# A change to a kernel

A Trainium2 kernel in raw Bass. Each change is traced through the code before it is run; then its result is given, and at the end why.

## The inputs

From the reference program:

~~~python
D_MODEL = 1024
BATCH = 1
SEQ = 512
DEPTH = 2
GRID_W = 64
CTX_LEN = 256
HEAD_DIM = 64
ROPE_BASE = 10000.0
EPS = 1e-6
NEG_INF = -1e30
ATTN_SCALE = HEAD_DIM ** -0.5
Q_BLOCK = 128
CHUNK = 128
A_GROUPS = 4
A_GROUP_DIM = 128
A_WIDTH = A_GROUPS * A_GROUP_DIM
B_HEADS = 4
B_QK_WIDTH = 2 * B_HEADS * HEAD_DIM
B_V_DIM = 2 * HEAD_DIM
B_V_WIDTH = B_HEADS * B_V_DIM
KV_START = 2 * A_WIDTH + B_QK_WIDTH
EVEN_IN = 2 * A_WIDTH + 2 * B_QK_WIDTH + B_V_WIDTH
EVEN_OUT = A_WIDTH + B_V_WIDTH
C_HEADS = 16
C_KV_HEADS = 4
C_GROUP = C_HEADS // C_KV_HEADS
WINDOW = 128
C_Q_WIDTH = C_HEADS * HEAD_DIM
C_KV_WIDTH = C_KV_HEADS * HEAD_DIM
C_IN = C_Q_WIDTH + 2 * C_KV_WIDTH
FFN_HIDDEN = ((8 * D_MODEL + 3 * 256 - 1) // (3 * 256)) * 256
N_EVEN = (DEPTH + 1) // 2
N_ODD = DEPTH // 2
ALPHA = (2 * DEPTH) ** 0.25
BETA = (8 * DEPTH) ** -0.25
LN_EPS = 1e-6
D_FF = ((math.ceil(8 * D_MODEL / 3) + 255) // 256) * 256
RWKV_HEAD = 64
D_A = 3 * D_MODEL // 4
H_A = D_A // RWKV_HEAD
def setup_inputs(seed=0):
    out = dict(first_inputs(seed))
    for name, value in second_inputs(seed + 1).items():
        if name != "x":
            out[name + "_2"] = value
    return out
def setup_inputs(seed=0):
    import zlib
    import numpy as np
    out = dict(_drawn_inputs(seed))
    spreads = {}
    factors = {'norm1_g': 8.0,
     'norm2_g': 6.718,
     'sgu_b': 3.604,
     'diff_lq1': 200.0,
     'diff_lk1': 4.423,
     'diff_lq2': 4.447,
     'diff_subln_g': 8.0,
     'odd_sink': 8.0,
     'final_g': 2.812,
     'ctx_2': 14.806,
     'ada_b_2': 5.44,
     'ev_w2_2': 8.0,
     'ev_a0_2': 8.0,
     'ev_a2_2': 6.339,
     'ev_k_k_2': 170.932,
     'ev_k_a_2': 6.936,
     'ev_r_k_2': 3.054,
     'ev_lnx_g_2': 200.0,
     'ev_lnx_b_2': 200.0,
     'ev_pool_scale_2': 37.187,
     'od_rpb_2': 64.0}
    for name, (base, spread) in spreads.items():
        noise = np.random.default_rng([zlib.crc32(name.encode()), seed]).standard_normal(out[name].shape)
        drawn = base * np.exp(spread * noise) if base else spread * noise
        out[name] = __import__('jax').numpy.asarray(drawn.astype(out[name].dtype))
    for name, factor in factors.items():
        out[name] = (out[name] * factor).astype(out[name].dtype)
    return out
~~~

## The kernel

This version passes the check below. Parts that the changes do not touch are left out, as marked.

~~~python
import math
from contextlib import ExitStack
import concourse.bass as bass
from concourse import mybir
F32 = mybir.dt.float32
F32R = mybir.dt.float32r
ALU = mybir.AluOpType
ACT = mybir.ActivationFunctionType
AX = mybir.AxisListType
P = 128
D = 1024
KC = D // P
LAT, CTX = 512, 256
TOK = LAT + CTX
HEAD = 64
# ... lines 16 to 18 left out
HALF = FC // 2
SIDE = 4
# ... lines 21 to 25 left out
LAM_INIT = 0.8 - 0.6 * math.exp(-0.3 * 0)
SCALE = HEAD ** -0.5
RC = 64
NCH = TOK // RC
# ... lines 30 to 46 left out
ROWCOL = {"lam": 0, "sink": 256, "sgu_b": 272}
NROWS = 784
class Stage:
    def __init__(self, k, name):
        self.k, self.name = k, name
# ... lines 52 to 65 left out
    def sb(self, name, shape, dtype=F32):
        return self.k.tmp.enter_context(self.k.nc.sbuf_tensor(f"{self.name}_{self.k.stage_no}_{name}", shape, dtype))
# ... lines 68 to 75 left out
class Feed:
    def __init__(self, k, plan, ring, name):
        self.plan, self.at = plan, 0
        self.ring = ring
        self.landed = [k.nc.alloc_semaphore(f"{name}_landed{s}") for s in range(RING)]
        self.used = [k.nc.alloc_semaphore(f"{name}_used{s}") for s in range(RING)]
        base = [0] * RING
        self.base = []
        for _, n, pattern in plan:
            self.base.append(list(base))
            for slot, *_ in pattern:
                base[slot] += n
# ... lines 88 to 90 left out
        before = self.base[stage][slot] + sum(1 for e in pattern[:j] if e[0] == slot)
        return slot, before, sum(1 for e in pattern if e[0] == slot)
    def issue(self, sp, stage, i, ahead=None, only=None):
        for j, (slot, src, mul, off) in enumerate(self.plan[stage][2]):
# ... lines 95 to 103 left out
            sp.dma_start(self.ring[:, slot, 0:w], t).then_inc(self.landed[slot], 16)
    def program(self, sp, side=None):
        s = self.at
        n = self.plan[s][1]
        self.issue(sp, s, 0, ahead=False)
# ... lines 109 to 120 left out
        slot, before, per = self.count(self.at, j)
# ... lines 122 to 125 left out
    def wait_done(self, eng, i, j):
        slot, before, per = self.count(self.at, j)
        eng.wait_ge(self.used[slot], per * i + before + 1)
class Split:
    def __init__(self, k, st, slots, width=KC * P):
        self.k, self.slots = k, slots
        self.high = st.sb("high", [P, slots, width], F32R)
        self.low = st.sb("low", [P, slots, width], F32R)
        self.products, self.high_ready = st.sem("products"), st.sem("high_ready")
    def start(self, pe):
        pe.sem_inc(self.products, self.slots)
    def entry(self, i, j, base):
        return len(self.k.feed.plan[self.k.feed.at][2]) * i + base + j
    def write_high(self, act, i, j, base=0):
        feed = self.k.feed
        slot, before, per = feed.count(feed.at, j)
        w = feed.plan[feed.at][2][j][1].shape[2]
        act.wait_ge(feed.landed[slot], 16 * per * i + 16 * (before + 1))
        act.wait_ge(self.products, self.entry(i, j, base) + 1)
        act.activation(self.high[:, j % self.slots, 0:w], feed.ring[:, slot, 0:w], ACT.Copy).then_inc(self.high_ready, 1)
    def write_low(self, pool, i, j, base=0):
        feed = self.k.feed
        slot, before, per = feed.count(feed.at, j)
        w = feed.plan[feed.at][2][j][1].shape[2]
        pool.wait_ge(self.high_ready, self.entry(i, j, base) + 1)
        pool.tensor_tensor(self.low[:, j % self.slots, 0:w], feed.ring[:, slot, 0:w],
                           self.high[:, j % self.slots, 0:w].bitcast(F32), ALU.subtract).then_inc(feed.used[slot], 1)
    def wait(self, pe, i, j):
        feed = self.k.feed
        slot, before, per = feed.count(feed.at, j)
        pe.wait_ge(feed.used[slot], per * i + before + 1)
        return j % self.slots
    def wait_done(self, eng, i, j, base=0):
        eng.wait_ge(self.products, self.entry(i, j, base) + 1 + self.slots)
    def products_of(self, pe, dst, weights, values, first=True, last=True):
# ... lines 161 to 164 left out
class ModulationProducts:
    def __init__(self, k, st, names):
        self.k, self.names = k, names
        self.vec = st.sb("mod_vec", [P, KC, 32])
        self.pick4, self.pick = st.sb("mod_pick4", [P, 4, 2]), st.sb("mod_pick", [P, 2])
        self.zeroed, self.vec_ready = st.sem("mod_zeroed"), st.sem("mod_vec_ready")
        self.pick_landed, self.pick_ready = st.sem("mod_pick_landed"), st.sem("mod_pick_ready")
    def load(self, sp):
        picked = self.k.io["ident"].rearrange("p (q r) -> p q r", q=4)[:, :, 0:2]
        sp.dma_start(self.pick4[:, :, :], picked).then_inc(self.pick_landed, 16)
    def scalar(self, act):
        act.wait_ge(self.zeroed, 1)
        for s, name in enumerate(self.names):
            ins = act.activation(self.vec[:, :, s], col(self.k, name, 0, KC), ACT.Silu)
        ins.then_inc(self.vec_ready, 1)
    def vector(self, dve):
        dve.memset(self.vec[:, :, :], 0.0).then_inc(self.zeroed, 1)
        dve.wait_ge(self.pick_landed, 16)
        for q in (0, 2):
            dve.tensor_tensor(self.pick4[:, q, :], self.pick4[:, q, :], self.pick4[:, q + 1, :], ALU.add)
        dve.drain()
        dve.tensor_tensor(self.pick[:, :], self.pick4[:, 0, :], self.pick4[:, 2, :], ALU.add).then_inc(self.pick_ready, 1)
    def product(self, pe, acc, c, weights):
        q = c % 4
        return pe.matmul(acc[32 * q:32 * q + 32, :], self.vec[:, c, :], weights, start=c < 4, stop=c >= 4)
# ... lines 190 to 209 stand in the diff
            side.done(mm, j)
    def copy(self, dve, i, group):
        self.k.side.wait_done(dve, i, 3)
# ... lines 213 to 218 stand in the diff
            pe.wait_ge(self.products.pick_ready, 1)
# ... lines 220 to 230 stand in the diff
    pass
def program(nc, io, out):
    k = K()
    k.nc = nc
    k.io = io
    k.stage_no = 0
    with ExitStack() as ctx:
        def sb(name, shape):
            return ctx.enter_context(nc.sbuf_tensor(name, shape, F32))
        k.h = sb("h", [P, KC, TOK])
        k.ring = sb("ring", [P, RING, SLOT])
        k.small = sb("small", [P, NSMALL])
        k.mod, k.mod_next = sb("mod_even", [P, 6 * KC, 2]), sb("mod_odd", [P, 6 * KC, 2])
        k.ones = sb("ones", [P, P])
        k.eps = sb("eps", [P, 2])
        k.ps = ctx.enter_context(nc.psum_tensor("ps", [P, 8, 512], F32))
# ... lines 247 to 254 left out
        k.feed = Feed(k, weight_plan(io), k.ring, "weights")
        k.side = Feed(k, side_plan(io), None, "side")
        first = max(s.num for s in k.side.used) + 1
        k.sem_pools = [range(first, first + 58), range(first + 58, first + 116)]
        k.padded = nc.dram_tensor("padded_bias", (16 * DR, PADW), F32).ap()
        k.saved_h = nc.dram_tensor("saved_h", (P, KC, TOK), F32).ap()
# ... lines 261 to 267 stand in the diff
            project_in(k, "diff_in", DIFF_WORK, 5, TOK, rope=True)
        with ExitStack() as k.tmp:
            diff_attention(k)
        project_out(k, TOK, 2, True)
        with channel_mixer(k):
            feed_forward(k, TOK, 5, True, lambda st: rms_stream(k, st, TOK, "ffn", 0), ("c", "cc"), col(k, "ada_b", 48, 48))
# ... lines 274 to 304 left out
class mixer:
    def __init__(self, k, split, mo_tokens, qkv=None, lora=False):
        self.k, self.split, self.mo_tokens, self.qkv, self.lora = k, split, mo_tokens, qkv, lora
    def __enter__(self):
# ... lines 309 to 317 left out
        if self.lora:
            wide = lambda name: k.mo_stack.enter_context(k.nc.sbuf_tensor(f"{name}{k.stage_no}", [P, 2, TOK], F32R))
            k.lora = (wide("lora_high"), wide("lora_low"), k.mo_stack.enter_context(k.nc.sbuf_tensor(f"lora_gate{k.stage_no}", [P, TOK], F32)))
# ... lines 321 to 325 left out
class channel_mixer(mixer):
    def __init__(self, k):
        self.k = k
# ... lines 329 to 342 left out
                  [("v", [20, 21, 22, 23], 4)] + NEIGHBOUR_FEATURES[11:16])
LORA_ORDER = (3, 4, 0, 1, 2)
# ... lines 345 to 351 stand in the diff
        return [part for h in range(2) for part in (
# ... lines 353 to 356 left out
    return [
        ada(io["ada0"]),
# ... lines 359 to 366 left out
        ("neighbour", 1, [(j % RING, nw, 0, tile) for j, tile in enumerate(entry_tiles(NEIGHBOUR_WORK))]),
# ... lines 368 to 374 stand in the diff
    a = COL[name][0] + at
    return k.small[:, a:a + n]
def region(k, r, n=TOK):
    return k.psf[:, 1024 * r:1024 * r + n]
def load_inputs(k):
    with Stage(k, "load") as st:
# ... lines 381 to 391 left out
def store(k, out):
    with Stage(k, "store") as st:
        @st.block.sync
# ... lines 395 to 408 stand in the diff
        @st.block.sync
        def _(sp):
            products.load(sp)
# ... lines 412 to 423 left out
        def _(pe):
            def turn(g):
                pe.wait_ge(rows_copied, g + 1)
                for n in range(4):
                    mm = products.turn(pe, outs, 8 * g + 2 * n, rows[:, g % 2, :], n)
                mm.then_inc(turned, 1)
            pe.wait_ge(products.vec_ready, 1)
            for g in range(GROUPS):
                if g >= 2:
                    pe.wait_ge(rows_copied, g - 1)
                for j in range(RING):
                    slot = feed.wait(pe, g, j)
                    for c_ in range(KC):
                        mm = products.product(pe, acc[:, g % 2, j * P:(j + 1) * P], c_, k.ring[:, slot, c_ * P:(c_ + 1) * P])
                    feed.done(mm, j)
                if g == 1:
# ... lines 440 to 448 stand in the diff
        def _(dve):
            products.vector(dve)
            for g in range(GROUPS):
                feed.wait_done(dve, g, RING - 1)
# ... lines 453 to 465 stand in the diff
                 zeros[0:120, 0:PADW].unsqueeze(1).to_broadcast([120, 2, PADW])).then_inc(k.bias_sem, 16)
# ... lines 467 to 479 left out
        mm = pe.matmul(k.ps[32 * i:32 * i + 32, bank, 0:q], k.ones[:, 0:32], values[:, q * i:q * (i + 1)], start=first, stop=last)
    return mm
class StreamSums:
    def __init__(self, k, st, tokens, bank, updated, base, squares=None):
        self.k, self.tokens, self.bank, self.updated, self.base, self.sq = k, tokens, bank, updated, base, squares
        self.squared, self.summed = st.sem("stream_squared"), st.sem("stream_summed")
    def scalar(self, act, c):
        act.wait_ge(self.updated, self.base + c + 1)
        if c >= len(self.sq):
            act.wait_ge(self.summed, c - len(self.sq) + 1)
        act.activation(self.sq[c % len(self.sq)], self.k.h[:, c, 0:self.tokens], ACT.Square).then_inc(self.squared, 1)
    def tensor(self, pe, c):
        if self.sq:
            pe.wait_ge(self.squared, c + 1)
            values = self.sq[c % len(self.sq)]
        else:
            pe.wait_ge(self.updated, self.base + c + 1)
            values = self.k.h[:, c, 0:self.tokens]
        quarter_sums(self.k, pe, self.bank, values, self.tokens // 4, c == 0, c == KC - 1).then_inc(self.summed, 1)
class TokenSums:
    def __init__(self, k, st, tokens):
        self.k, self.n, self.q = k, tokens, tokens // 4
        self.pick, self.picks_ready = st.sb("pick", [P, 4, P], F32R), st.sem("picks_ready")
        self.factor = st.sb("factor", [P, self.q])
        self.high, self.low = st.sb("factor_high", [P, self.q], F32R), st.sb("factor_low", [P, self.q], F32R)
    def build(self, act):
        act.activation(self.pick[:, :, :], self.k.ones[:, :].unsqueeze(1).to_broadcast([P, 4, P]), ACT.Copy, scale=0.0)
        act.drain()
        for i in range(4):
            rows = slice(32 * i, 32 * i + 32)
# ... lines 510 to 531 left out
class NormedStream:
    def __init__(self, k, st, tokens, scale_at, shift_at, gain, offset=None, kept=False, context=False, by_columns=False,
# ... lines 534 to 538 left out
        self.sums = None if rooted else TokenSums(k, st, self.normed)
        self.sq = st.sb("norm_sq", [P, 4, TOK]) if squares is None else squares
        self.gains, self.shifts = st.sb("norm_gains", [P, KC, 2]), st.sb("norm_shifts", [P, KC, 2])
        self.bank, self.root = bank, region(k, r, self.normed)
# ... lines 543 to 556 left out
    def load(self, sp):
        if self.context:
            sp.dma_start(self.k.h[:, :, LAT:TOK], self.k.io["ctx2"]).then_inc(self.landed, 16)
# ... lines 560 to 566 left out
    def gpsimd(self, pool, only=None):
        k, n = self.k, self.tokens
        for c in self.by_pool if only is None else (only,):
            pool.wait_ge(self.high_ready, c + 1)
            pool.tensor_tensor(k.hn[1][:, c, 0:n], self.sq[:, c % 4, 0:n], k.hn[0][:, c, 0:n].bitcast(F32),
                               ALU.subtract).then_inc(self.low_pool, 1)
    def tensor(self, pe):
        n = self.normed
        if self.offset is not None:
            pe.wait_ge(self.mean_split, 1)
            self.sums.spread(pe, self.root).then_inc(self.mean_spread, 1)
            for c in range(KC):
                pe.wait_ge(self.squared, c + 1)
                self.sums.add(pe, self.bank, self.sq[:, c % 4, 0:n], c == 0, c == KC - 1).then_inc(self.summed, 1)
        pe.wait_ge(self.split_ready, 1)
        self.sums.spread(pe, self.root).then_inc(self.spread, 1)
# ... lines 583 to 589 left out
    def scalar(self, act):
        if self.offset is not None:
            self.sums.build(act)
            self.squares(act)
        self.roots(act)
        if self.offset is None:
            self.sums.build(act)
# ... lines 597 to 599 left out
    def high(self, act, chunks=range(KC)):
        k = self.k
        for c in chunks:
# ... lines 603 to 605 left out
            for a, b, s in spans(self.tokens):
# ... lines 607 to 609 left out
                if self.by_columns and a == 0:
                    grid, groups = dst.rearrange("p (j r c) -> p j r c", r=8, c=8), by_groups(src)
# ... lines 612 to 646 left out
        n, sums = self.normed, self.sums
# ... lines 648 to 652 left out
    def vector(self, dve, weights=None):
        if self.offset is not None:
            self.centre(dve)
            dve.wait_ge(self.summed, KC)
        if self.rooted:
            self.prepare(dve)
        else:
            self.factor(dve, self.prepare)
        if weights:
            weights()
        self.apply(dve)
    def factor(self, dve, meanwhile=None):
        sums = self.sums
# ... lines 666 to 752 left out
        sums = TokenSums(k, st, tokens)
# ... lines 754 to 799 left out
def tile_products(k, pe, i, j, dst, src, tokens, split=None, chunks=range(KC), first=True, last=True):
# ... lines 801 to 827 left out
        mm = split.products_of(pe, dst, (src[0][:, c, ts], src[1][:, c, ts]),
                               (split.high[:, slots, cols], split.low[:, slots, cols]), c == 0, c == KC - 1)
# ... lines 830 to 837 left out
        sums = StreamSums(k, st, tokens, 6, updated, 0, [sq[:, 0, :], sq[:, 1, :]] if squares else None)
# ... lines 839 to 911 left out
def feed_forward(k, tokens, gate_at, squares, stream, next_c=None, next_bias=None):
    feed, side = k.feed, k.side
    FIRST, UP, DOWN = 2, 4 * (HALF // 2), 8
    with ExitStack() as k.tmp, Stage(k, "feed") as st:
# ... lines 916 to 924 left out
        if next_c:
            side.ring = st.sb("side_ring", [P, SIDE, KC * P])
            sm = SideModulation(k, st, next_c)
        sums = StreamSums(k, st, tokens, 4, y_free, 10, [gate] if squares else None)
# ... lines 929 to 962 left out
        def _(pe):
            split.start(pe)
            for h in range(2):
# ... lines 966 to 1002 left out
                mm.then_inc(split.products, 1)
# ... lines 1004 to 1012 left out
        def _(act):
            act.sem_inc(gated, 1)
            for h in range(2):
                (first, e), (up, e1), (down, e2) = sections(h)
                def store_high(n):
                    act.wait_ge(multiplied, n + (HALF * h + 2))
                    act.activation(hid[0][:, bass.ds(n, 1), :].rearrange("p a t -> p (a t)"), whole,
                                   ACT.Copy).then_inc(hid_high_ready, 1)
# ... lines 1021 to 1054 left out
        def _(dve):
            dve.sem_inc(multiplied, 1)
            dve.sem_inc(y_free, 2)
            for h in range(2):
                (first, e), (up, e1), (down, e2) = sections(h)
                def chunk(i, p, n, eb):
# ... lines 1061 to 1065 left out
                    dve.tensor_tensor(hid[1][:, bass.ds(n, 1), :].rearrange("p a t -> p (a t)"), whole, high,
                                      ALU.subtract).then_inc(hid_low_ready, 1)
# ... lines 1068 to 1090 left out
                else:
                    for n in range(DOWN):
# ... lines 1093 to 1099 stand in the diff
            side.at = side_base + 4
    if next_c:
        k.mod, k.mod_next = k.mod_next, k.mod
def constants(k, st, *names):
    return [st.sb(n, list(k.io[n].shape)) for n in names]
def project_in(k, name, work, slots, q_tokens, rope=False, more=None, stream=None):
    feed = k.feed
    T = TOK // P
    entries, at = [], 0
# ... lines 1109 to 1113 left out
    with ExitStack() as k.tmp, Stage(k, name) as st:
# ... lines 1115 to 1117 left out
        if rope:
            rot, cos, sin = constants(k, st, "rot", "cos", "sin")
            tmp = st.sb("rope_tmp", [P, LAT])
            landed, turned, roped = st.sem("constants_landed"), st.sem("turned"), st.sem("roped")
# ... lines 1122 to 1144 left out
        def _(pe):
            def turn(f):
                if f == 0:
                    pe.wait_ge(landed, 48)
                pe.wait_ge(feature_copied, f + 1)
                if f >= 2:
                    pe.wait_ge(roped, f - 1)
                dst, _, _ = place(features[f])
                pe.matmul(turned_bank(f), rot[:, :], dst[:, 0:LAT], start=True, stop=True).then_inc(turned, 1)
# ... lines 1154 to 1158 left out
            for n, (kind, tiles, _) in enumerate(work):
                if kind == "v":
# ... lines 1161 to 1163 left out
                    for t in range(T):
# ... lines 1165 to 1170 left out
                        else:
                            mm.then_inc(split.products, len(tiles))
# ... lines 1173 to 1185 left out
        def _(act):
# ... lines 1187 to 1196 left out
            groups = 0
            for n, (kind, tiles, first) in enumerate(work):
                last = entries[n] + len(tiles) - 1
                if kind == "v":
                    if norm and norm.kept and not groups:
                        act.wait_ge(norm.keep_done, 1)
                    for t in range(T):
                        if t < T - 1:
                            act.wait_ge(values_done, groups * (T - 1) + t + 1)
                        else:
                            split.wait_done(act, 0, last)
                        bank = 4 + (groups * T + t) % 2
                        act.activation(k.v[:, t, P * first:P * (first + len(tiles))], k.ps[:, bank, 0:P * len(tiles)],
                                       ACT.Copy).then_inc(values_copied, 1)
                    groups += 1
                    refill(n)
                else:
# ... lines 1214 to 1219 left out
                    act.activation(dst[:, 0:tokens], src, ACT.Copy, scale=scale).then_inc(feature_copied, 1)
# ... lines 1221 to 1240 left out
class PairAttention:
    def __init__(self, k, st, steps, width, lead):
        self.k, self.steps, self.lead = k, steps, lead
        self.narrow = width <= 512
        self.ident, self.ident_landed = st.sb("ident", [P, P]), st.sem("ident_landed")
        self.scores = st.sb("scores", [P, 2, lead + width])
        self.probs = st.sb("probs", [P, 2, 2, lead + width])
        self.turned = st.sb("turned", [P, 2, 2, P * max(len(step["blocks"]) for step in steps)])
        self.least = st.sb("least", [P, 2, 2])
        self.negmax = st.sb("negmax", [P, 2, 2])
        self.sums = st.sb("sums", [P, 2, 2])
# ... lines 1252 to 1256 left out
        self.values_done, self.out_read = st.sem("values_done"), st.sem("out_read")
    def load(self, sp):
        sp.dma_start(self.ident[:, :], self.k.io["ident"]).then_inc(self.ident_landed, 16)
# ... lines 1260 to 1266 left out
    def tensor(self, pe):
        k, steps = self.k, self.steps
        before = 2 if self.narrow else 1
        def scores(n):
# ... lines 1271 to 1273 left out
            for at, (a, b, key) in enumerate(step["parts"]):
                for s in range(2):
                    rows = slice(64 * s, 64 * s + 64)
# ... lines 1277 to 1279 left out
        def turn(n, s):
            pe.wait_ge(self.probs_ready[s], n + 1)
            if self.narrow and n:
                pe.wait_ge(self.turned_ready, 2 * (n - 1) + s + 1)
            elif not self.narrow and (n or s):
                pe.wait_ge(self.turned_ready, 2 * n + s)
            for b, at in enumerate(steps[n]["blocks"]):
                block = self.probs[:, n % 2, s, self.lead + at:self.lead + at + P]
                mm = pe.transpose(self.turn_area(n, s)[:, b * P:(b + 1) * P], block, self.ident[:, :])
            mm.then_inc(self.turn_done, 1)
# ... lines 1290 to 1325 left out
    def weigh(self, dve, n):
        for s in range(2):
            dve.wait_ge(self.exp_done, 2 * n + s + 1)
            dve.reciprocal(self.recip[:, n % 2, s:s + 1], self.sums[:, n % 2, s:s + 1]).then_inc(self.recip_ready, 1)
        dve.drain()
        probs = self.probs[:, n % 2, 0, self.lead:self.lead + self.steps[n]["n"]]
        dve.tensor_scalar(probs, probs, self.recip[:, n % 2, 0:1], None, ALU.mult).then_inc(self.probs_ready[0], 1)
# ... lines 1333 to 1336 left out
    def scalar(self, act):
# ... lines 1338 to 1345 left out
        def copy(n, s):
# ... lines 1347 to 1350 left out
            act.activation(self.turned[:, n % 2, s, 0:P * len(steps[n]["blocks"])], area, ACT.Copy).then_inc(self.turned_ready, 1)
# ... lines 1352 to 1360 left out
    def put_out(self, dve, pair, by_columns=False):
        dve.wait_ge(self.values_done, 4 * pair + 4)
        dst, src = self.k.mo[:, pair, :], self.out(pair)
        if by_columns:
            dst, src = by_groups(dst), src.rearrange("p (j r c) -> p j r c", r=8, c=8)
        dve.tensor_copy(dst, src).then_inc(self.out_read, 1)
def gating_mlp(k):
    nc, feed = k.nc, k.feed
    T, G = TOK // P, 4
    with Stage(k, "gating") as st:
# ... lines 1371 to 1374 left out
        rows = st.sb("rows", [P, NROWS])
# ... lines 1376 to 1385 left out
        def _(sp):
            sp.dma_start(wst[:, :, :], k.io["sgu_wt"]).then_inc(landed, 16)
            sp.dma_start(rows[:, :], k.io["rows"].partition_broadcast(P)).then_inc(landed, 16)
# ... lines 1389 to 1400 left out
        def _(pe):
# ... lines 1402 to 1405 left out
            def mix(g):
                pe.wait_ge(normed, g + 1)
                if g >= 2:
                    pe.wait_ge(done, g - 1)
                for t in range(T):
                    mm = pe.matmul(region(k, MIX_REGION[g])[:, t * P:(t + 1) * P], v[:, t, g * P:(g + 1) * P], wst[:, g, :],
                                   start=True, stop=True)
                mm.then_inc(mixed, 1)
# ... lines 1414 to 1421 left out
            pe.sem_inc(split.products, 4)
# ... lines 1423 to 1431 left out
        def _(act):
# ... lines 1433 to 1451 left out
            act.activation(rstd[:, :, :], mv[:, :, :, 1], ACT.Sqrt, bias=k.eps[:, 0:1]).then_inc(root_ready, 1)
# ... lines 1453 to 1455 left out
        def _(dve):
# ... lines 1457 to 1468 left out
            for g in range(G):
                for t in range(T):
                    part = v[:, t, g * P:(g + 1) * P]
# ... lines 1472 to 1474 left out
            for g in range(G):
                dve.wait_ge(mixed, g + 1)
                bias = rows[:, ROWCOL["sgu_b"] + g * P:ROWCOL["sgu_b"] + (g + 1) * P]
                mo = k.mo[:, g, :]
                dve.tensor_tensor(mo.rearrange("p (t c) -> p t c", t=T), region(k, MIX_REGION[g]).rearrange("p (t c) -> p t c", t=T),
                                  bias.unsqueeze(1).to_broadcast([P, T, P]), ALU.add)
# ... lines 1481 to 1483 left out
    feed.at += 1
# ... lines 1485 to 1491 stand in the diff
        junk = st.sb("junk", [P, HEAD])
# ... lines 1493 to 1495 left out
        turned = st.sb("turned", [P, 2, TOK])
        negmax = st.sb("negmax", [P, 2, 2])
        sums, ratio = st.sb("sums", [P, 2, N]), st.sb("ratio", [P, 2, 2])
        o, osq = st.sb("o", [P, N, P]), st.sb("osq", [P, T, P])
        squares, scale = st.sb("squares", [P, N]), st.sb("scale", [P, N])
        dots_ready, lam_exp, lam_ready = st.sem("dots_ready"), st.sem("lam_exp"), st.sem("lam_ready")
        scores_done, max_ready, exp_done = st.sem("scores_done"), st.sem("max_ready"), st.sem("exp_done")
        mixed_ready, turn_done, turned_ready = st.sem("mixed_ready"), st.sem("turn_done"), st.sem("turned_ready")
# ... lines 1504 to 1509 stand in the diff
                keys = [(0, 512), (512, 768)] if t < LAT // P else [(512, 768)]
                units.append(dict(h=h, t=t, keys=keys, off=keys[0][0], n=TOK - keys[0][0]))
        @st.block.sync
# ... lines 1513 to 1518 stand in the diff
            for h in range(H):
                pool.wait_ge(out_read, T * (h + 1))
                if h:
                    pool.wait_ge(squares_read, h)
                part = o[:, T * h:T * (h + 1), :]
                pool.tensor_tensor(osq[:, :, :], part, part, ALU.mult).then_inc(squared, 1)
        @st.block.tensor
        def _(pe):
            def scores(n):
# ... lines 1528 to 1533 stand in the diff
                        mm = pe.matmul(region(k, s)[:, a - u["off"]:b - u["off"]], k.q[half, u["h"], u["t"] * P:(u["t"] + 1) * P],
# ... lines 1535 to 1537 left out
            def turn(n):
                pe.wait_ge(mixed_ready, n + 1)
                if n:
                    pe.wait_ge(turned_ready, n)
                for b in range(units[n]["n"] // P):
                    cols = slice(b * P, (b + 1) * P)
                    mm = pe.transpose(region(k, 2)[:, cols], mixed[:, n % 2, cols], ident[:, :])
                mm.then_inc(turn_done, 1)
# ... lines 1546 to 1567 stand in the diff
                    pe.wait_ge(head_read, h - 1)
                for t in range(T):
# ... lines 1570 to 1572 left out
        def _(act):
            def exps(n):
# ... lines 1575 to 1577 left out
                for s in range(2):
                    act.wait_ge(max_ready, 2 * n + s + 1)
                    act.activation(probs[:, n % 2, s, 0:u["n"]], scores_out[:, s, 0:u["n"]], ACT.Exp, bias=negmax[:, n % 2, s:s + 1], scale=-1.0,
                                   accum_out=sums[:, s, n:n + 1]).then_inc(exp_done, 1)
            def copy(n):
                act.wait_ge(turn_done, n + 1)
# ... lines 1584 to 1594 stand in the diff
            act.activation(scale[:, :], scale[:, :], ACT.Sqrt).then_inc(root_ready, 1)
            for h in range(H):
                act.wait_ge(head_turned, h + 1)
                act.activation(k.mo[:, 4 + h, :], region(k, h % 2), ACT.Copy, scale=gain[:, :]).then_inc(head_read, 1)
        @st.block.vector
        def _(dve):
            def maxima(n):
                u = units[n]
                for s in range(2):
                    dve.wait_ge(scores_done, 2 * n + s + 1)
                    if n:
                        dve.wait_ge(exp_done, 2 * n + s - 1)
                    dve.tensor_tensor_reduce(scores_out[:, s, 0:u["n"]], region(k, s, u["n"]), none[:, 0:u["n"]], -1.0, HUGE,
                                             ALU.add, ALU.min, negmax[:, n % 2, s:s + 1]).then_inc(max_ready, 1)
            def weigh(n):
                m = n % 2
                dve.wait_ge(exp_done, 2 * n + 2)
                dve.reciprocal(ratio[:, m, 0:1], sums[:, 1, n:n + 1])
                dve.drain()
                dve.scalar_tensor_tensor(out=ratio[:, m, 1:2], in0=sums[:, 0, n:n + 1], scalar=ratio[:, m, 0:1], in1=lam[:, :],
                                         op0=ALU.mult, op1=ALU.mult)
                dve.drain()
            def mix(n):
                u, m = units[n], n % 2
                if n >= 2:
                    dve.wait_ge(turn_done, n - 1)
                dve.scalar_tensor_tensor(out=mixed[:, m, 0:u["n"]], in0=probs[:, m, 1, 0:u["n"]], scalar=ratio[:, m, 1:2],
# ... lines 1622 to 1648 stand in the diff
                    add_squares(n // T - 1)
# ... lines 1650 to 1655 stand in the diff
            dve.scalar_tensor_tensor(out=scale[:, :], in0=squares[:, :], scalar=1.0 / P, in1=scale[:, :],
                                     op0=ALU.mult, op1=ALU.add).then_inc(scale_ready, 1)
            dve.wait_ge(root_ready, 1)
            dve.reciprocal(scale[:, :], scale[:, :])
            dve.drain()
            for h in range(H):
# ... lines 1662 to 1667 stand in the diff
        rows, sinks = st.sb("rows", [P, NROWS]), st.sb("sinks", [P, 16])
        landed = st.sem("constants_landed")
# ... lines 1670 to 1687 left out
        N = len(steps)
# ... lines 1689 to 1692 left out
        def _(sp):
            sp.dma_start(mask[:, :], k.io["window_mask"]).then_inc(landed, 16)
            sp.dma_start(rows[:, :], k.io["rows"].partition_broadcast(P)).then_inc(landed, 16)
# ... lines 1696 to 1730 left out
def load_column_mask(k, sp):
    for kind, g in MASK_BLOCKS:
        a, b = max(16 * g - 8, 0), min(16 * g + 24, GRID_W)
        at = a - (16 * g - 8)
        for half in range(2):
            for r in range(8):
                row, rows = 64 * half + 8 * r, 16 * g + 8 * half
                sp.dma_start(k.column_mask[row:row + 8, kind, at:at + b - a],
                             k.io["column_mask"][rows:rows + 8, a:b]).then_inc(k.mask_sem, 16)
def neighbourhood_attention(k):
    LEFT = {0: [(128, 256), (64, 128)], 1: [(128, 384)], 2: [(256, 512)], 3: [(384, 512), (0, 64)]}
    AT, WIDTH = (256, 0, 0, 448), (192, 256, 256, 192)
    with Stage(k, "neighbour") as st:
        bias, raw_bias = st.sb("bias", [P, 2, 2, 640]), st.sb("raw_bias", [P, 2, 256])
# ... lines 1745 to 1763 left out
        N = len(steps)
# ... lines 1765 to 1842 left out
def lora_and_pooling(k):
    feed = k.feed
    wide_high, wide_low, gate = k.lora
    with Stage(k, "lora") as st:
# ... lines 1847 to 1860 left out
        zeroed, copied, mixed, landed, pooled_ready, products = (st.sem("zeroed"), st.sem("copied"), st.sem("mixed"),
# ... lines 1862 to 1963 left out
class HeadSums:
    def __init__(self, k, st):
        self.k = k
        self.bones, self.pick = st.sb("bones", [P, P]), st.sb("pick", [P, 4, P])
        self.zeroed, self.landed = st.sem("pick_zeroed"), st.sem("bones_landed")
    def clear(self, pool):
        pool.memset(self.pick[:, :, :], 0.0).then_inc(self.zeroed, 1)
    def load(self, sp):
        sp.dma_start(self.bones[:, :], self.k.io["bones"]).then_inc(self.landed, 16)
        sp.wait_ge(self.zeroed, 1)
        for q in range(4):
            for h in range(2):
                sp.dma_start(self.pick[32 * q + 16 * h:32 * q + 16 * h + 16, q, :],
                             self.k.io["bones"][64 * h:64 * h + 16, :]).then_inc(self.landed, 16)
# ... lines 1978 to 1993 left out
def rwkv_in(k):
# ... lines 1995 to 1997 left out
    with Stage(k, "rwkv_in") as st:
        split = Split(k, st, 4)
        sums = HeadSums(k, st)
        raw = st.sb("raw", [P, 3, RAWW])
        mix, unit = st.sb("mix", [P, 2, 3, TOK]), st.sb("unit", [P, 2, TOK])
# ... lines 2003 to 2114 left out
def rwkv_pairs(k):
# ... lines 2116 to 2124 left out
    with Stage(k, "rwkv") as st:
        sums = HeadSums(k, st)
# ... lines 2127 to 2146 left out
        turned, vt = st.sb("turned", [P, 2, NCH, 2, RC]), st.sb("vt", [P, 2, NCH, RC])
# ... lines 2148 to 2150 left out
        sm, sf = st.sb("sm", [P, 2, 2, HEAD]), st.sb("sf", [P, 2, HEAD])
        zs, sa = st.sb("zs", [P, 2, HEAD]), st.sb("sa", [P, 2, HEAD])
        t1, root = st.sb("t1", [P, TOK]), st.sb("root", [P, QT])
        S = {n: st.sem(n) for n in (
            "constants", "own_ready", "wa_landed", "landed", "val_even", "val_odd", "prep_done",
            "decay_done", "decay_ready", "decay_free", "a_done", "a_ready", "lin_ready", "cum_ready", "exp_ready", "op_done",
            "v_turned", "v_copied", "l_done", "lt_ready", "turn_done", "turn_copied",
            "ct_ready", "xd_first", "g_done", "g_copied", "u_done", "x_ready", "join_even", "join_odd",
            "state_ready", "z_done", "z_copied", "sa_done", "sa_copied", "ds_done", "y_done",
# ... lines 2160 to 2646 left out
        def _(dve):
# ... lines 2648 to 2679 left out
            def key_sums(j):
                both = kds[:, j % 3, :]
# ... lines 2682 to 2722 left out
            def advance(i):
# ... lines 2724 to 2761 left out
                if inverting:
                    inverse(i, 4, 2)
                    inverse(i, 4, 3)
                    for d in range(2):
                        dve.memset(sm[:, d, 0, :], 0.0).then_inc(S["state_ready"], 1)
# ... lines 2767 to 2775 left out
            def finish(j, part):
                if part == 0:
                    query(j, 1)
                    receptance(j, 1)
                if part == 1:
                    updates(j, 1)
                if part == 2:
                    key_sums(j)
# ... lines 2784 to 2829 left out
def _tiles(w, kc=KC):
    w = w.reshape(kc, P, -1, P)
    return w.transpose(2, 1, 0, 3).reshape(-1, P, kc * P)
def _features(v):
    return v.reshape(-1, P).T
def _constants(np):
# ... lines 2836 to 2865 left out
    for g, win in enumerate((2, 4, 8, 16)):
        for a, n in ((0, LAT), (LAT, CTX)):
            tt = np.arange(n)
            inv[64 * (g % 2):64 * (g % 2) + 64, g // 2, a:a + n] = 1.0 / (np.clip(tt + win // 2, 0, n) - np.clip(tt - win // 2, 0, n))
    c["pool_inv"] = inv
    return {n: np.ascontiguousarray(a, dtype=np.float32) for n, a in c.items()}
def _layout(np, x):
    a = _constants(np)
    both = np.concatenate([x["x"][0], x["ctx"][0]], 0)
    a["h0"] = both.T.reshape(KC, P, TOK).transpose(1, 0, 2)
# ... lines 2876 to 2882 stand in the diff
            a[f"ffn_d{n}"] = w.reshape(2, HALF, P, KC, P).transpose(0, 3, 2, 1, 4).reshape(2 * KC, P, HALF * P)
    a["even_in"], a["even_out"] = _tiles(x["even_w_in"][0]), _tiles(x["even_w_out"][0])
    w = x["odd_w_qkv"][0]
    order = [8 * c + 4 * s + j for c in range(2) for j in range(4) for s in range(2)]
    wq = w[:, :1024].reshape(D, 16, HEAD)[:, order].reshape(D, 1024)
    a["odd_in"] = _tiles(np.concatenate([wq, w[:, 1024:]], 1))
    a["odd_out"] = _tiles(x["odd_w_out"][0].reshape(16, HEAD, D)[order].reshape(1024, D))
# ... lines 2890 to 2915 left out
    io = {n: nc.dram_tensor(f"in_{n}", v.shape, F32, kind="ExternalInput").ap() for n, v in arrays.items()}
# ... lines 2917 to 2921 left out
~~~

## The check

Each version is built for the chip and then run in the instruction-level simulator with its race detector on. The run must end, and the outputs must be finite and agree with the reference within bounds. A version can fail by a data race, a semaphore race, a deadlock, NaN or inf, wrong values, a read of memory that it has not written, or a refusal by the build. The simulator fills memory that was never written with NaN and refuses most reads of bytes that still belong to an earlier tile.

## Change 1, to the kernel above

~~~diff
--- before.py
+++ after.py
@@ -190,20 +190,19 @@
     def turn(self, pe, bank, at, rows, n):
         return pe.matmul(bank[:, bass.ds(at, 2)], rows[:, n * P:(n + 1) * P], self.pick[:, :], start=True, stop=True)
 class SideModulation:
-    GROUPS = 6 * D // 512
-    def __init__(self, k, st, names):
-        self.k = k
+    def __init__(self, k, st, names, groups=6 * D // 512, bank=6, at=0):
+        self.k, self.groups = k, groups
         self.products = ModulationProducts(k, st, names)
         self.rows = st.sb("side_rows", [P, 512])
         self.rows_copied, self.turned = st.sem("side_rows_copied"), st.sem("side_turned")
-        self.bank, self.acc = k.ps[:, 6, 0:2 * 48], k.ps[:, 7, :]
-    def accumulate(self, pe, i, group):
+        self.bank, self.acc = k.ps[:, bank, at:at + 8 * groups], k.ps[:, 7, :]
+    def accumulate(self, pe, i, group, slots=range(SIDE)):
         side = self.k.side
         if isinstance(group, int) and group == 0:
             pe.wait_ge(self.products.vec_ready, 1)
         else:
             pe.wait_ge(self.rows_copied, group)
-        for j in range(4):
+        for j in slots:
             slot = side.wait(pe, i, j)
             for b in range(2):
                 mm = self.products.product(pe, self.acc, 2 * j + b, side.ring[:, slot, 512 * b:512 * b + 512])
@@ -213,6 +212,11 @@
         if not (isinstance(group, int) and group == 0):
             dve.wait_ge(self.turned, group)
         dve.tensor_copy(self.rows[:, :], self.acc).then_inc(self.rows_copied, 1)
+    def copy_by_scalar(self, act, group):
+        self.k.side.wait_done(act, group, SIDE - 1)
+        if group:
+            act.wait_ge(self.turned, group)
+        act.activation(self.rows[:, :], self.acc, ACT.Copy).then_inc(self.rows_copied, 1)
     def turn(self, pe, group):
         pe.wait_ge(self.rows_copied, group + 1)
         if isinstance(group, int) and group == 0:
@@ -220,11 +224,11 @@
         for n in range(4):
             mm = self.products.turn(pe, self.bank, 8 * group + 2 * n, self.rows, n)
         mm.then_inc(self.turned, 1)
-    def finish(self, dve, bias):
-        dve.wait_ge(self.turned, self.GROUPS)
+    def finish(self, dve, dst, bias):
+        dve.wait_ge(self.turned, self.groups)
         both = self.bank.rearrange("p (n s) -> p n s", s=2)
         for s in range(2):
-            dve.tensor_tensor(self.k.mod_next[:, :, s], both[:, :, s], bias, ALU.add)
+            dve.tensor_tensor(dst[:, :, s], both[:, :, s], bias, ALU.add)
 def spans(tokens):
     return [(0, LAT, 0), (LAT, TOK, 1)] if tokens == TOK else [(0, LAT, 0)]
 class K:
@@ -261,7 +265,7 @@
         k.mixed_pairs = nc.dram_tensor("mixed_pairs", (PAIRS, 4, P, TOK), F32).ap()
         k.bias_table = nc.dram_tensor("bias_table", (16, 2, 8, 8, 8, 32), F32).ap()
         load_inputs(k)
-        modulation(k, "c", "cc", "ada_b", 0)
+        modulation(k, "c", "cc", "ada_b")
         with mixer(k, True, TOK, (4, TOK, 4, 512)):
             with ExitStack() as k.tmp:
                 gating_mlp(k)
@@ -345,7 +349,7 @@
 RWKV_TILES = [6 * kind + i for i in range(PAIRS) for kind in (1, 0, 2)]
 def weight_plan(io):
     def ada(w):
-        return ("modulation", 12, [(s, w, 4, s) for s in range(4)])
+        return ("modulation", 4, [(s, w, 4, s) for s in range(4)])
     def out(w):
         return ("project_out", 2, [(s, w, 4, s) for s in range(4)])
     def ffn(g, u, d):
@@ -368,7 +372,8 @@
         out(io["od_out"]), *ffn(io["ffn_g3"], io["ffn_u3"], io["ffn_d3"]),
     ]
 def side_plan(io):
-    return [part for w in ("ada1", "ada2", "ada3") for h in range(2) for part in (
+    late = ("late", 8, [(s, io["ada0"], 4, 16 + s) for s in range(SIDE)])
+    return [late] + [part for w in ("ada1", "ada2", "ada3") for h in range(2) for part in (
         ("first", 1, [(s % SIDE, io[w], 0, 24 * h + s) for s in range(4)]),
         ("up", HALF // 2, [(s % SIDE, io[w], 4, 24 * h + 4 + s) for s in range(4)]))]
 def col(k, name, at=0, n=1):
@@ -395,14 +400,14 @@
         def _(sp):
             sp.dma_start(out, k.h[:, :, 0:LAT]).then_inc(k.out_sem, 16)
             sp.wait_ge(k.out_sem, 16)
-def modulation(k, c, cc, bias, layer):
+def modulation(k, c, cc, bias):
     feed = k.feed
-    GROUPS = 12
+    GROUPS = 4
     with ExitStack() as k.tmp, Stage(k, "modulation") as st:
         products = ModulationProducts(k, st, (c, cc))
         rows = st.sb("rows", [P, 2, 512])
         rows_copied, turned, group_read = st.sem("rows_copied"), st.sem("turned"), st.sem("group_read")
-        acc, outs = k.ps[:, 0:2, :], k.ps[:, 2, 0:2 * 48]
+        acc, outs = k.ps[:, 0:2, :], k.ps[:, 2, 0:8 * GROUPS]
         norm = rms_stream(k, st, TOK, "mixer", 0, bank=5, r=3)
         loaded = st.sem("stream_loaded")
         sums = StreamSums(k, st, TOK, 5, loaded, 0, [norm.sq[:, c, :] for c in range(4)])
@@ -440,9 +445,10 @@
                     pe.wait_ge(products.pick_ready, 1)
                 if g > 0:
                     turn(g - 1)
-                if g < KC:
-                    sums.tensor(pe, g)
-                elif g == KC + 1:
+                if g < 2:
+                    for c_ in range(4 * g, 4 * g + 4):
+                        sums.tensor(pe, c_)
+                elif g == 2:
                     norm.tensor(pe)
             turn(GROUPS - 1)
         @st.block.vector
@@ -453,13 +459,13 @@
                 if g >= 2:
                     dve.wait_ge(turned, g - 1)
                 dve.tensor_copy(rows[:, g % 2, :], acc[:, g % 2, :]).then_inc(rows_copied, 1)
-                if g == KC:
+                if g == 1:
                     dve.wait_ge(sums.summed, KC)
                     norm.factor(dve)
             dve.wait_ge(turned, GROUPS)
             both = outs.rearrange("p (n s) -> p n s", s=2)
             for s in range(2):
-                dve.tensor_tensor(k.mod[:, :, s], both[:, :, s], col(k, bias, layer * 48, 48), ALU.add)
+                dve.tensor_tensor(k.mod[:, 0:4 * GROUPS, s], both[:, :, s], col(k, bias, 0, 4 * GROUPS), ALU.add)
     feed.at += 1
 def pad_bias(k, sp, zeros):
     sp.dma_start(k.padded.rearrange("(p r) c -> p r c", p=120),
@@ -1093,7 +1099,7 @@
                         split.wait_done(dve, n // 4, n % 4, e2)
                         residual(k, dve, tokens, gate_at, n, n % 2).then_inc(y_free, 1)
             if next_c:
-                sm.finish(dve, next_bias)
+                sm.finish(dve, k.mod_next, next_bias)
             feed.at, side.at = base, side_base
         feed.at = base + 6
         if next_c:
@@ -1485,7 +1491,11 @@
 def diff_attention(k):
     H, T = 4, TOK // P
     N = H * T
+    FIRST = 2 * KC
     with Stage(k, "diff") as st:
+        side = k.side
+        side.ring = st.sb("side_ring", [P, SIDE, KC * P])
+        sm = SideModulation(k, st, ("c", "cc"), (6 * KC - FIRST) // 4, 1, 2 * P)
         ident, ident_landed = st.sb("ident", [P, P]), st.sem("ident_landed")
         rows, rows_landed = st.sb("rows", [P, NROWS]), st.sem("rows_landed")
         dots, lam, gain = st.sb("dots", [P, 2]), st.sb("lam", [P, 1]), st.sb("gain", [P, 1])
@@ -1504,6 +1514,7 @@
         values_done, out_read, squared = st.sem("values_done"), st.sem("out_read"), st.sem("squared")
         squares_read, scale_ready, root_ready = st.sem("squares_read"), st.sem("scale_ready"), st.sem("root_ready")
         scaled, head_turned, head_read = st.sem("scaled"), st.sem("head_turned"), st.sem("head_read")
+        out_area = k.ps[:, 6, 0:P]
         units = []
         for h in range(H):
             for t in range(T):
@@ -1513,6 +1524,9 @@
         def _(sp):
             sp.dma_start(rows[:, :], k.io["rows"].partition_broadcast(P)).then_inc(rows_landed, 16)
             sp.dma_start(ident[:, :], k.io["ident"]).then_inc(ident_landed, 16)
+            sm.products.load(sp)
+            for g in range(sm.groups):
+                side.issue(sp, side.at, g)
         @st.block.gpsimd
         def _(pool):
             st.clear_last(pool)
@@ -1528,6 +1542,8 @@
                 u = units[n]
                 if n > 0:
                     pe.wait_ge(max_ready, 2 * n)
+                if n >= 5 and n % 3 == 2:
+                    sm.turn(pe, (n - 5) // 3)
                 for at, (a, b) in enumerate(u["keys"]):
                     for s in range(2):
                         half = slice(64 * s, 64 * s + 64)
@@ -1546,22 +1562,27 @@
             def values(n):
                 u = units[n]
                 pe.wait_ge(turned_ready, n + 1)
-                if n >= 2:
-                    pe.wait_ge(out_read, n - 1)
+                if n:
+                    pe.wait_ge(out_read, n)
                 tiles = range(u["off"] // P, T)
                 for b, tile in enumerate(tiles):
-                    mm = pe.matmul(k.ps[:, 6 + n % 2, 0:P], turned[:, n % 2, b * P:(b + 1) * P],
+                    mm = pe.matmul(out_area, turned[:, n % 2, b * P:(b + 1) * P],
                                    k.v[:, tile, u["h"] * P:(u["h"] + 1) * P], start=b == 0, stop=b == len(tiles) - 1)
                 mm.then_inc(values_done, 1)
-            pe.wait_ge(ident_landed, 16)
             scores(0)
             for n in range(N + 2):
                 if n + 1 < N:
                     scores(n + 1)
+                if n == 1:
+                    pe.wait_ge(ident_landed, 16)
                 if 1 <= n <= N:
                     turn(n - 1)
                 if n >= 2:
                     values(n - 2)
+                if n == N + 1:
+                    sm.turn(pe, sm.groups - 1)
+                if 1 <= n < N and n % 3:
+                    sm.accumulate(pe, n // 3, n // 3, range(0, 2) if n % 3 == 1 else range(2, SIDE))
             for h in range(H):
                 pe.wait_ge(scaled, h + 1)
                 if h >= 2:
@@ -1584,11 +1605,15 @@
                 if n >= 2:
                     act.wait_ge(values_done, n - 1)
                 act.activation(turned[:, n % 2, 0:units[n]["n"]], region(k, 2, units[n]["n"]), ACT.Copy).then_inc(turned_ready, 1)
-            act.wait_ge(dots_ready, 1)
-            act.activation(dots[:, :], dots[:, :], ACT.Exp).then_inc(lam_exp, 1)
+            sm.products.scalar(act)
             for n in range(N + 1):
                 if n < N:
                     exps(n)
+                if n == 0:
+                    act.wait_ge(dots_ready, 1)
+                    act.activation(dots[:, :], dots[:, :], ACT.Exp).then_inc(lam_exp, 1)
+                if n and n % 3 == 0:
+                    sm.copy_by_scalar(act, n // 3 - 1)
                 if n:
                     copy(n - 1)
             act.wait_ge(scale_ready, 1)
@@ -1622,27 +1647,29 @@
                                          in1=probs[:, m, 0, 0:u["n"]], op0=ALU.mult, op1=ALU.add).then_inc(mixed_ready, 1)
             def put_out(n):
                 dve.wait_ge(values_done, n + 1)
-                dve.tensor_copy(o[:, n, :], k.ps[:, 6 + n % 2, 0:P]).then_inc(out_read, 1)
+                dve.tensor_copy(o[:, n, :], out_area).then_inc(out_read, 1)
             def add_squares(h):
                 dve.wait_ge(squared, h + 1)
                 dve.tensor_reduce(squares[:, T * h:T * (h + 1)], osq[:, :, :], AX.X, ALU.add).then_inc(squares_read, 1)
             dve.memset(none[:, :], 0.0)
+            sm.products.vector(dve)
+            maxima(0)
             dve.wait_ge(rows_landed, 16)
             for j in range(2):
                 dve.tensor_tensor_reduce(junk[:, :], rows[:, 128 * j:128 * j + 64], rows[:, 128 * j + 64:128 * j + 128],
                                          1.0, 0.0, ALU.mult, ALU.add, dots[:, j:j + 1])
                 dve.drain()
             dve.tensor_scalar(gain[:, :], col(k, "subln"), 1.0 - LAM_INIT, None, ALU.mult).then_inc(dots_ready, 1)
-            dve.wait_ge(lam_exp, 1)
-            dve.scalar_tensor_tensor(out=lam[:, :], in0=dots[:, 1:2], scalar=LAM_INIT, in1=dots[:, 0:1],
-                                     op0=ALU.subtract, op1=ALU.subtract)
-            dve.drain()
-            for n in range(N + 1):
+            for n in range(1, N + 1):
                 if n < N:
                     maxima(n)
-                if n:
-                    weigh(n - 1)
-                    mix(n - 1)
+                if n == 1:
+                    dve.wait_ge(lam_exp, 1)
+                    dve.scalar_tensor_tensor(out=lam[:, :], in0=dots[:, 1:2], scalar=LAM_INIT, in1=dots[:, 0:1],
+                                             op0=ALU.subtract, op1=ALU.subtract)
+                    dve.drain()
+                weigh(n - 1)
+                mix(n - 1)
                 if n >= 3:
                     put_out(n - 3)
                 if n >= T + 4 and n % T == 4:
@@ -1650,6 +1677,7 @@
             put_out(N - 2)
             put_out(N - 1)
             add_squares(H - 1)
+            sm.finish(dve, k.mod[:, FIRST:6 * KC, :], col(k, "ada_b", FIRST, 6 * KC - FIRST))
             dve.drain()
             dve.scalar_tensor_tensor(out=scale[:, :], in0=sums[:, 0, :], scalar=EPS, in1=sums[:, 0, :], op0=ALU.mult, op1=ALU.mult)
             dve.drain()
@@ -1662,6 +1690,7 @@
                 part = o[:, T * h:T * (h + 1), :]
                 dve.tensor_tensor(part, part, scale[:, T * h:T * (h + 1)].unsqueeze(2).to_broadcast([P, T, P]),
                                   ALU.mult).then_inc(scaled, 1)
+    side.at += 1
 def window_attention(k):
     with Stage(k, "window") as st:
         mask, = constants(k, st, "window_mask")
@@ -2876,7 +2905,8 @@
     a["ctx2"] = x["ctx_2"][0].T.reshape(KC, P, CTX).transpose(1, 0, 2)
     for l in range(2):
         for n, w in ((l, x["ada_w"][l]), (2 + l, x["ada_w_2"][l])):
-            a[f"ada{n}"] = w.reshape(4, 2, P, 12, 512).transpose(3, 0, 2, 1, 4).reshape(48, P, 1024) if n else _tiles(w)
+            groups = w.reshape(4, 2, P, 12, 512).transpose(3, 0, 2, 1, 4).reshape(48, P, 1024)
+            a[f"ada{n}"] = groups if n else np.concatenate([_tiles(w[:, :2 * D]), groups[16:]])
         a[f"ffn_g{l}"], a[f"ffn_u{l}"] = _tiles(x["ffn_w_in"][l][:, :FF]), _tiles(x["ffn_w_in"][l][:, FF:])
         a[f"ffn_g{2 + l}"], a[f"ffn_u{2 + l}"] = _tiles(x["ffn_w1_2"][l]), _tiles(x["ffn_w3_2"][l])
         for n, w in ((l, x["ffn_w_out"][l]), (2 + l, x["ffn_w2_2"][l])):
~~~

### Trace

1. Hunks in order.
- `SideModulation.__init__`: takes `groups`, `bank`, `at`; `self.bank` is `k.ps[:, bank, at:at + 8 * groups]`, `acc` stays bank 7.
- `accumulate` takes `slots`. New `copy_by_scalar` copies bank 7 to `rows` on ACT. `finish` takes `dst`.
- `modulation`: `layer` dropped, plan count and `GROUPS` 12 to 4, `outs` 32 columns, sums and `norm.tensor` moved to g<2 and g==2, `norm.factor` to g==1, write of `k.mod[:, 0:16]`.
- `side_plan`: new first stage `late`, 8 trips, offsets `16 + s`.
- `feed_forward`: passes `k.mod_next`.
- `diff_attention`: `side_ring`, `sm` with 8 groups in bank 1, columns 256:320; `out_area` bank 6 only.
- SP loads the pick and issues 8 groups. PE gains `sm.turn` and `sm.accumulate`; `values` waits `out_read >= n`; the `ident_landed` wait moves.
- ACT gains Silu and `copy_by_scalar`; the `dots` Exp moves. DVE gains `products.vector` and `finish`; `maxima(0)` and `lam` move. `side.at += 1`.
- `_layout`: `ada0` is 16 tiles plus `groups[16:]`.

2. Layout. `_tiles(w[:, :2048])` gives 16 entries and `groups[16:]` gives 32, total 48. Late trip g reads entries 4g+16+s, so 16 to 47. Entry 16 is column group 4, columns 2048 onward, mod chunk 16 = `FIRST`. Trip g fills bank columns 8g+2n, chunk 4g+n, and 32 chunks match `k.mod[:, 16:48]` and the 32-wide bias. Chunks from 16 are written before the stage ends; `project_out(k, TOK, 2, True)` follows it.

3. `modulation` stage. Is `norm.sq` enough with four slots? `StreamSums.scalar` waits `summed >= c - 3` for c ≥ 4, and PE sums c=0..3 at g=0, c=4..7 at g=1. DVE at g=1 copies rows, then waits `summed >= 8`, reached within PE's g=1 trip after `turn(0)`, which needs only `rows_copied >= 1`. PE at g=2 waits `rows_copied >= 1`, runs `turn(1)` (needs 2, given before the factor), then `norm.tensor` waits `split_ready` from `factor`. DVE's g=2 follows the factor. No cycle appears. The ACT and SP lines of this stage are left out.

4. Bank 7. `values` now writes bank 6 only, which frees bank 7 for `acc`. `values(n)` waits `out_read >= n`, i.e. `put_out(n-1)`, issued at DVE trip n+2 after `maxima(n+2)` and `mix(n+1)`. PE trip n+2 runs `scores(n+3)`, `turn(n+1)`, `values(n)`. `scores(n+2)` came one trip earlier, so DVE trip n+2 does not depend on `values(n)`. For n=23: `out_read >= 23` is `put_out(22)`, after the loop, needing `values_done >= 23`, given at PE trip 24. Closed.

5. Accumulator handshake. Group g accumulates at PE trips 3g+1 (slots 0,1) and 3g+2 (slots 2,3); group 7 at 22 and 23. Both wait `rows_copied >= g`. ACT copies group g at trip 3g+3 after `wait_done(act, g, 3)`, placed behind `exps(3g+3)`, whose scores were issued at PE trip 3g+2. PE trip 3g+3 `turn(3g+2)` waits `turned_ready >= 3g+2`, from `copy(3g+1)` at ACT trip 3g+2. The ACT copy needs `turned >= g`: `sm.turn(g-1)` sits in `scores(3g+2)`, PE trip 3g+1. No cycle. Chunks c<4 start separate quadrants, which the Trainium skill (PSUM — Partial Sum Buffer) says are independent zero regions, and no other matmul touches bank 7.

6. Bank 1 sharing. `region(k, 0)` covers banks 0 and 1; 768 columns use bank 1 columns 0:256, and `sm.bank` is 256:320. DVE `maxima(n)` reads bank 1. `sm.turn(g)` in `scores(3g+5)` follows `max_ready >= 2n`, so earlier maxima are done, and the next maxima wait on `scores_done` from later matmuls, which complete in program order. `start=True` in the scores clears written-bits, not data, and each `products.turn` is a single matmul. The last turn, at PE trip 25, follows `scores(23)`, `turn(23)` (`mixed_ready >= 24`, hence after `maxima(23)` through `exp_done`).

7. Final read of bank 1. `finish` waits `turned >= 8` and reads on DVE. The head transposes later write `region(k, h % 2)` after `scaled >= h+1`; `dve.drain()` follows `finish` before `scaled` is raised. That drain closes it.

8. Moved `lam` chain. `dots` is written, drained, `dots_ready` raised; ACT Exp waits for it after `exps(0)`, which needs only `maxima(0)`, now ahead of the `rows_landed` wait. `lam` waits `lam_exp`, drains, then `weigh(0)` reads it. `ident_landed` is awaited at n==1 before `turn(0)`. All ordered.

9. Neighbours on DVE. The new order is `dve.memset(none[:, :], 0.0)`, `sm.products.vector(dve)`, `maxima(0)`, and `maxima` reads `none[:, 0:u["n"]]`. Earlier, the drains in the `dots` loop stood between write and read. Are they replaced? `vector` has `dve.drain()` after the two `pick4` adds, which comes after the memset and before `maxima(0)`. That line closes it.

10. `vec` and `pick`. `vec` is memset with `zeroed`, Silu waits for it, PE waits `vec_ready` at group 0. `pick` is awaited in `turn` at group 0. The Silu pair raises `vec_ready` on the second instruction only, on a queue the Trainium skill (PSUM — Partial Sum Buffer) calls strict FIFO.

11. `rows` reuse. `copy_by_scalar(g)` waits `turned >= g`, so turn g-1 has read `rows`. `turn(g)` waits `rows_copied >= g+1`. Semaphore `turned` counts 1 to 8 with no skipped value.

12. Side ring. Trip g reuses slot s after `used[s]`; the waits in `issue` and `wait` are left out. `self.base` adds 8 per slot for the later stages, and `side.at += 1` moves `side_base` to 1. `copy` in `feed_forward` is untouched.

13. Space and semaphores. The stage gains 16384 bytes of ring, 2048 of rows and 1024+32+8 of `vec` and picks, about 19 KiB per partition. The total cannot be formed since many allocations are left out. Six semaphores join: 18 named ones are printed, two pools hold 58 each. The ACT copy from PSUM to SBUF in fp32 is legal.

14. Weighing. No printed line yields a certain fault. The riskiest new access is `sm.turn` writing bank 1 while DVE reads scores there; `pe.wait_ge(max_ready, 2 * n)` just above it closes that. The read of `none` is closed by the drain in `vector`. Remaining risk lies in SBUF growth of 19 KiB and in unprinted feed lines. The forecast is a pass.

Verdict before the run: it passes the check (chance of passing: 66 in 100).

### Result

The version passed the check.

## Why change 1 passed

A near version failed with a data race:

~~~text
PsumBankConflict: PSUM bank conflict (core 0): PE WRITE(ps) and the earlier DVE READ(ps) both use PSUM bank 6, partitions 0-31, and nothing orders them: the earlier instruction is DVE instruction #189 and engine PE is only synchronized with DVE instructions through #188.
Prior Instruction I-2874 : DVE TensorCopy wait:S[diff_5_values_done]>=1 out=[dt.float32@diff_5_o_set:[[3072, 128], [1, 128]]] in=[dt.float32@ps_set+3072:[[4096, 128], [1, 128]]]  update:S[diff_5_out_read]++1
[cut]
~~~

From that version to this one (the hunks that bear on the fault; 5 others are left out):

~~~diff
--- before.py
+++ after.py
@@ -1515,5 +1515,5 @@
         squares_read, scale_ready, root_ready = st.sem("squares_read"), st.sem("scale_ready"), st.sem("root_ready")
         scaled, head_turned, head_read = st.sem("scaled"), st.sem("head_turned"), st.sem("head_read")
-        out_area = lambda n: k.ps[:, 6, P * (n % 2):P * (n % 2) + P]
+        out_area = k.ps[:, 6, 0:P]
         units = []
         for h in range(H):
@@ -1561,9 +1563,9 @@
                 u = units[n]
                 pe.wait_ge(turned_ready, n + 1)
-                if n >= 2:
-                    pe.wait_ge(out_read, n - 1)
+                if n:
+                    pe.wait_ge(out_read, n)
                 tiles = range(u["off"] // P, T)
                 for b, tile in enumerate(tiles):
-                    mm = pe.matmul(out_area(n), turned[:, n % 2, b * P:(b + 1) * P],
+                    mm = pe.matmul(out_area, turned[:, n % 2, b * P:(b + 1) * P],
                                    k.v[:, tile, u["h"] * P:(u["h"] + 1) * P], start=b == 0, stop=b == len(tiles) - 1)
                 mm.then_inc(values_done, 1)
@@ -1648,5 +1648,5 @@
             def put_out(n):
                 dve.wait_ge(values_done, n + 1)
-                dve.tensor_copy(o[:, n, :], out_area(n)).then_inc(out_read, 1)
+                dve.tensor_copy(o[:, n, :], out_area).then_inc(out_read, 1)
             def add_squares(h):
                 dve.wait_ge(squared, h + 1)
~~~

The tightest place is PSUM bank 6, once `sm.acc` takes bank 7. In the kernel before the change, `values(n)` wrote `k.ps[:, 6 + n % 2, 0:P]`, so alternate banks made `out_read >= n - 1` sufficient.

The rule comes from the Trainium skill (PSUM — Partial Sum Buffer): two engines in one bank and quadrant collide even on disjoint columns. The message applies the same rule.

The near version alternated only columns, `k.ps[:, 6, P * (n % 2):P * (n % 2) + P]`, and kept the old wait. I-2874 is `put_out(0)`: it waits `values_done >= 1` and reads `ps_set+3072`, which is 6 × 512. The message is cut before the PE instruction. It is likely `values(1)` at PE trip 3, which skips the wait under `if n >= 2`. Its latest tie to DVE is `turn(2)` waiting for `mix(2)`, issued just before `put_out(0)`. That fits "#188" against "#189".

This version holds through `if n: pe.wait_ge(out_read, n)`. Each `values(n)` starts after `put_out(n - 1)` has completed, and `put_out(n)` waits `values_done >= n + 1`, so writes and reads of `out_area` alternate. On a chip: not run.

The trace in hindsight. Step 4 decided it: it quoted `out_read >= n` and showed no cycle, though it never stated the bank rule, and step 14 ranked bank 1 riskier than bank 6.

False words:
- Step 13, "18 named ones are printed": 20, with `ident_landed` and `rows_landed`.
- Step 5, "Both wait `rows_copied >= g`": group 0 waits `vec_ready`.
- Step 5, "placed behind `exps(3g+3)`": group 7 copies at ACT trip 24, which has no `exps`.

Steps 3, 6, 7, 8 and 12 rested on left-out lines: in step 6 the `start=True` and the `scores_done` increment of the score matmuls, in step 8 the opening lines of `exps`. Step 3 also called the SP lines of `modulation` left out, though `products.load(sp)` is printed. The pass settles, for build and simulator only, that the 19496 added bytes fit and the unprinted feed waits suffice.

To carry over. When two alternating PSUM banks are folded into one, recheck the writer's wait against every read of that bank: alternating columns give no separation, so the matmul must wait for the immediately preceding copy.
